# Final normalisation: output scaling shared between VectorE and GpSimd, with ScalarE preparing the operands

A Trainium2 kernel in raw Bass, reviewed for correctness before it was run.

## The reference

~~~python
import jax, jax.numpy as jnp
from jax import lax
import numpy as np
D_MODEL = 1024
BATCH = 1
SEQ = 512
DEPTH = 2
GRID_W = 64
CTX_LEN = 256
MIX_WIDTH = D_MODEL
RET_WIDTH = MIX_WIDTH // 2
RET_HEADS = 8
RET_HEAD_DIM = RET_WIDTH // RET_HEADS
FOURIER_WIDTH = MIX_WIDTH // 4
FOURIER_GROUPS = 4
CONV_WIDTH = MIX_WIDTH // 4
CONV_GROUPS = 4
CHUNK = 128
ROPE_BASE = 10000.0
FFN_HIDDEN = ((8 * D_MODEL // 3 + 127) // 128) * 128
EPS = 1e-6
Q0 = 0
K0 = Q0 + RET_WIDTH
V0 = K0 + RET_WIDTH
G0 = V0 + RET_WIDTH
F0 = G0 + RET_WIDTH
CB0 = F0 + FOURIER_WIDTH
CC0 = CB0 + CONV_WIDTH
CH0 = CC0 + CONV_WIDTH
IN_WIDTH = CH0 + CONV_WIDTH
kernel_name = 'hybrid_retention_fourier_shortconv_dit'
def rmsnorm(x, g=None):
    xf = x.astype(jnp.float32)
    y = xf * lax.rsqrt(jnp.mean(xf * xf, axis=-1, keepdims=True) + EPS)
    if g is not None:
        y = y * g.astype(jnp.float32)
    return y.astype(x.dtype)
def dwconv3(x, w):
    xp = jnp.pad(x, ((0, 0), (1, 1), (0, 0)))
    return xp[:, :-2] * w[0] + xp[:, 1:-1] * w[1] + xp[:, 2:] * w[2]
def axial_rope(T):
    rows = T // GRID_W
    row = jnp.repeat(jnp.arange(rows, dtype=jnp.float32), GRID_W)
    col = jnp.tile(jnp.arange(GRID_W, dtype=jnp.float32), rows)
    n_freq = RET_HEAD_DIM // 4
    freq = ROPE_BASE ** (-jnp.arange(n_freq, dtype=jnp.float32) / n_freq)
    ang = jnp.concatenate([row[:, None] * freq, col[:, None] * freq], axis=-1)
    return jnp.cos(ang)[None, :, None, :], jnp.sin(ang)[None, :, None, :]
def apply_rope(t, cos, sin):
    half = t.shape[-1] // 2
    t1, t2 = t[..., :half], t[..., half:]
    return jnp.concatenate([t1 * cos - t2 * sin, t1 * sin + t2 * cos], axis=-1)
def _to_chunks(t):
    B, T, H, d = t.shape
    return t.reshape(B, T // CHUNK, CHUNK, H, d)
def _state_decay(log_decay):
    i = jnp.arange(CHUNK, dtype=jnp.float32)
    zeta = jnp.exp(log_decay[:, None] * (CHUNK - 1.0 - i))
    return zeta, jnp.exp(log_decay * CHUNK)
def _chunk_states(kc, vc, log_decay, init):
    zeta, chunk_decay = _state_decay(log_decay)
    u = jnp.einsum('bnjhd,hj,bnjhe->nbhde', kc, zeta, vc)
    def step(state, u_n):
        return chunk_decay[None, :, None, None] * state + u_n, state
    final, prev = lax.scan(step, init, u)
    return prev, final
def retention_scan(q, k, v, log_decay, init):
    B, T, H, d = q.shape
    i = jnp.arange(CHUNK, dtype=jnp.float32)
    diff = i[:, None] - i[None, :]
    intra = jnp.where(diff >= 0, jnp.exp(log_decay[:, None, None] * jnp.maximum(diff, 0.0)), 0.0)
    xi = jnp.exp(log_decay[:, None] * (i + 1.0))
    qc, kc, vc = _to_chunks(q), _to_chunks(k), _to_chunks(v)
    scores = jnp.einsum('bnihd,bnjhd->bnhij', qc, kc) * intra
    o_intra = jnp.einsum('bnhij,bnjhe->bnihe', scores, vc)
    prev, final = _chunk_states(kc, vc, log_decay, init)
    o_cross = jnp.einsum('bnihd,hi,nbhde->bnihe', qc, xi, prev)
    return (o_intra + o_cross).reshape(B, T, H, d), final
def fourier_mix(f):
    B, T, Cf = f.shape
    fg = f.astype(jnp.float32).reshape(B, T, FOURIER_GROUPS, Cf // FOURIER_GROUPS)
    out = jnp.fft.fft2(fg, axes=(1, 3), norm='ortho').real
    return out.reshape(B, T, Cf).astype(f.dtype)
def _heads(a, B, T):
    return a.astype(jnp.float32).reshape(B, T, RET_HEADS, RET_HEAD_DIM)
def token_mixers(p, log_decay_f, log_decay_b, init_f, init_b, conv_w, rope):
    B, T, _ = p.shape
    q = _heads(p[..., Q0:K0], B, T)
    k = _heads(p[..., K0:V0], B, T) * RET_HEAD_DIM ** -0.5
    v = _heads(p[..., V0:G0], B, T)
    if rope is not None:
        cos, sin = rope
        q = apply_rope(q, cos, sin)
        k = apply_rope(k, cos, sin)
    o_f, s_f = retention_scan(q, k, v, log_decay_f, init_f)
    o_b, s_b = retention_scan(q[:, ::-1], k[:, ::-1], v[:, ::-1], log_decay_b, init_b)
    o = o_f + o_b[:, ::-1]
    o = o * lax.rsqrt(jnp.mean(o * o, axis=-1, keepdims=True) + EPS)
    ret = o.reshape(B, T, RET_WIDTH).astype(p.dtype) * jax.nn.silu(p[..., G0:F0])
    four = fourier_mix(p[..., F0:CB0])
    conv = p[..., CB0:CC0] * dwconv3(p[..., CC0:CH0] * p[..., CH0:IN_WIDTH], conv_w)
    return jnp.concatenate([ret, four, conv], axis=-1), s_f, s_b
def conv_ffn(h, w_up, w_conv, w_down):
    u = dwconv3(h @ w_up, w_conv)
    val, gate = jnp.split(u, 2, axis=-1)
    return (val * jax.nn.silu(gate)) @ w_down
def setup_inputs(seed: int = 0) -> dict:
    key = jax.random.key(seed)
    ks = jax.random.split(key, 14)
    f32 = jnp.float32
    def nrm(k, shape, scale):
        return jax.random.normal(k, shape, f32) * scale
    base = np.log(2.0 ** (5.0 + np.arange(RET_HEADS)) - 1.0).astype(np.float32)
    return {
        'x': nrm(ks[0], (BATCH, SEQ, D_MODEL), 1.0),
        'c': nrm(ks[1], (BATCH, D_MODEL), 1.0),
        'ctx': nrm(ks[2], (BATCH, CTX_LEN, D_MODEL), 1.0),
        'c_ctx': nrm(ks[3], (D_MODEL,), 1.0),
        'w_mod': nrm(ks[4], (DEPTH, D_MODEL, 6 * D_MODEL), D_MODEL ** -0.5),
        'b_mod': nrm(ks[5], (DEPTH, 6 * D_MODEL), 0.02),
        'w_in': nrm(ks[6], (DEPTH, D_MODEL, IN_WIDTH), D_MODEL ** -0.5),
        'ret_decay_logit': jnp.asarray(base) + nrm(ks[7], (DEPTH, 2, RET_HEADS), 0.1),
        'mix_conv_w': nrm(ks[8], (DEPTH, 3, CONV_WIDTH), 3 ** -0.5),
        'w_out': nrm(ks[9], (DEPTH, MIX_WIDTH, D_MODEL), MIX_WIDTH ** -0.5),
        'ffn_w_up': nrm(ks[10], (DEPTH, D_MODEL, 2 * FFN_HIDDEN), D_MODEL ** -0.5),
        'ffn_conv_w': nrm(ks[11], (DEPTH, 3, 2 * FFN_HIDDEN), 3 ** -0.5),
        'ffn_w_down': nrm(ks[12], (DEPTH, FFN_HIDDEN, D_MODEL), FFN_HIDDEN ** -0.5),
        'final_norm_g': 1.0 + nrm(ks[13], (D_MODEL,), 0.05),
    }
def reference(x, c, ctx, c_ctx, w_mod, b_mod, w_in, ret_decay_logit, mix_conv_w, w_out,
              ffn_w_up, ffn_conv_w, ffn_w_down, final_norm_g):
    B, T, _ = x.shape
    Bc, Lc, _ = ctx.shape
    rope = axial_rope(T)
    zero_state = jnp.zeros((Bc, RET_HEADS, RET_HEAD_DIM, RET_HEAD_DIM), jnp.float32)
    silu_c = jax.nn.silu(c)
    silu_cc = jax.nn.silu(c_ctx)
    for l in range(DEPTH):
        last = l == DEPTH - 1
        sh1, sc1, g1, sh2, sc2, g2 = jnp.split((silu_c @ w_mod[l] + b_mod[l])[:, None, :], 6, axis=-1)
        csh1, csc1, cg1, csh2, csc2, cg2 = jnp.split(silu_cc @ w_mod[l] + b_mod[l], 6)
        log_decay = jax.nn.log_sigmoid(ret_decay_logit[l].astype(jnp.float32))
        hc = rmsnorm(ctx) * (1 + csc1) + csh1
        if last:
            kv = hc @ w_in[l][:, K0:G0]
            kc = _heads(kv[..., :RET_WIDTH], Bc, Lc) * RET_HEAD_DIM ** -0.5
            vc = _heads(kv[..., RET_WIDTH:], Bc, Lc)
            st_f = _chunk_states(_to_chunks(kc), _to_chunks(vc), log_decay[0], zero_state)[1]
            st_b = _chunk_states(_to_chunks(kc[:, ::-1]), _to_chunks(vc[:, ::-1]), log_decay[1], zero_state)[1]
        else:
            y_c, st_f, st_b = token_mixers(hc @ w_in[l], log_decay[0], log_decay[1],
                                           zero_state, zero_state, mix_conv_w[l], None)
        hx = rmsnorm(x) * (1 + sc1) + sh1
        y_x, _, _ = token_mixers(hx @ w_in[l], log_decay[0], log_decay[1],
                                 st_f, st_b, mix_conv_w[l], rope)
        x = x + g1 * (y_x @ w_out[l])
        x = x + g2 * conv_ffn(rmsnorm(x) * (1 + sc2) + sh2, ffn_w_up[l], ffn_conv_w[l], ffn_w_down[l])
        if not last:
            ctx = ctx + cg1 * (y_c @ w_out[l])
            ctx = ctx + cg2 * conv_ffn(rmsnorm(ctx) * (1 + csc2) + csh2, ffn_w_up[l], ffn_conv_w[l], ffn_w_down[l])
    return rmsnorm(x, final_norm_g)
_drawn_inputs = setup_inputs
def setup_inputs(seed=0):
    import zlib
    import numpy as np
    out = dict(_drawn_inputs(seed))
    spreads = {}
    factors = {}
    for name, (base, spread) in spreads.items():
        noise = np.random.default_rng([zlib.crc32(name.encode()), seed]).standard_normal(out[name].shape)
        drawn = base * np.exp(spread * noise) if base else spread * noise
        out[name] = __import__('jax').numpy.asarray(drawn.astype(out[name].dtype))
    for name, factor in factors.items():
        out[name] = (out[name] * factor).astype(out[name].dtype)
    return out
~~~

## The kernel before

This version passed the check below.

Parts that the change does not touch are left out, as marked.

~~~python
import concourse.bass as bass
from concourse import mybir
from concourse.alu_op_type import AluOpType as ALU
import numpy as np
P = 128
T, C = 512, 256
TC = T + C
D = 1024
KB = D // P
DEPTH = 2
H, HD = 8, 64
HB = H * HD // P
CH = 128
NLC, NCC = T // CH, C // CH
FB = 256 // P
FG = 64
HID = 2816
NHB = HID // P
GROUPS = [8, 7, 7]
HALF = TC // 2
BANK = 512
EPS = 1e-6
GRID_W = 64
ROPE_BASE = 10000.0
SH1, SC1, G1, SH2, SC2, G2 = range(6)
START_SLOTS = 6
CG = 32
def start_place(b):
    return b if b < START_SLOTS else b - START_SLOTS + 2
Y_ORDER = [6, 7, 0, 1, 2, 3, 4, 5]
NLF = NLC // 2
def dft_slabs(layer):
    return NLF + (NCC if layer == 0 else 0)
def stream_plan():
    at, plan = 0, {}
    for l in range(DEPTH):
        for name, n in (("kvq", 3 * HB), ("cch", 2 * FB), ("cbf", 2 * FB), ("g", HB),
                        ("dft", dft_slabs(l)), ("out", KB)):
            plan[l, name] = at
            at += n
        for g, n in enumerate(GROUPS):
            plan[l, "up", g] = at
            at += 2 * n
# ... lines 44 to 47 left out
PLAN = stream_plan()
K_SLABS, V_SLABS, Q_SLABS = [0, 1, 2, 4], [3, 5, 7, 9], [6, 8, 10, 11]
def k_slab(l, j):
    return PLAN[l, "kvq"] + K_SLABS[j]
def v_slab(l, j):
    return PLAN[l, "kvq"] + V_SLABS[j]
def q_slab(l, j):
    return PLAN[l, "kvq"] + Q_SLABS[j]
def slab_blocks(s):
    for l in range(DEPTH):
        for g, n in enumerate(GROUPS):
            if PLAN[l, "down", g] <= s < PLAN[l, "down", g] + KB:
                return n
    return KB
def narrow(s):
    return PLAN[0, "dft"] + NLF <= s < PLAN[0, "dft"] + NLF + NCC
def pair_uses(s):
    return (s - sum(dft_slabs(l) for l in range(DEPTH) if PLAN[l, "dft"] < s)) // 2
MOD_ORDER = ([(0, k, b) for k in (SC1, SH1, G1, SH2, SC2, G2) for b in range(KB)]
             + [(1, k, b) for k in (SC1, SH1, G1, SH2, SC2, G2) for b in range(KB)])
MOD_START = 2 * KB
NORMS = ["n2_0", "n1_1", "n2_1", "final"]
def group_tokens(a, b):
    return (b - a) // (P // CG)
def norm_parts(name):
    return [(0, 0, T), (1, T, TC)] if name in NORMS[:2] else [(0, 0, C), (0, C, T)]
POOL_LOWS = ([5, 6, 7], [1, 3, 5])
POOL_LOWS_ALL = sum(len(ks) for ks in POOL_LOWS)
HIGH_LAG, LOW_LAG = 1, 6
SUMS_BEHIND, ROOTS_BEHIND = (0, 3), (0, 7)
NT = 5
def pool_lows_before(name, part, k):
    return POOL_LOWS_ALL * NORMS.index(name) + part * len(POOL_LOWS[0]) + len([j for j in POOL_LOWS[part] if j < k])
def low_ready(norms, pool_low, name, part, k):
    if k in POOL_LOWS[part]:
        return pool_low, pool_lows_before(name, part, k) + 1
    first = part * (KB - len(POOL_LOWS[0]))
    return norms[name]["h_ready"], first + len([j for j in range(k + 1) if j not in POOL_LOWS[part]])
MODS_UNIT = [2, 2, 2, 2, 4, 4, 0, 0]
MODS_SLAB = {2: 2, 6: 2, 7: 2, 9: 2, 10: 2, 11: 2, 12: 2, 13: 2}
MODS_KVQ = sum(MODS_UNIT)
MODS_FIRST_OUT = [2, 2, 2, 2]
MODS_LAST = 2
MODS_AT = {PLAN[0, "up", g] + 2 * i + 1: 1 for g in (0, 1) for i in range(GROUPS[g])}
MODS_AT.update({PLAN[0, "down", g] + j: n for g, pair in ((0, (2, 2)), (1, (2, 1)), (2, (2, 1)))
                for j in range(KB - 2 * (g == 2)) for n in (pair[j % 2],)})
EARLY_LOWS = KB - FB
VALUES_EARLY = 2
KEYS_EARLY = 4
MIXER_LEAD = KB
MIXER_TAIL = 4
STATE_SHARE = 2
MOD_KIND = [SC1, SH1, G1, SH2, SC2, G2]
# ... lines 101 to 131 left out
def build_program(nc, io):
    fp32, f32r = mybir.dt.float32, mybir.dt.float32r
    ACT = mybir.ActivationFunctionType
# ... lines 135 to 177 left out
    Y = at("Y", [P, KB, TC], work)
# ... lines 179 to 187 left out
    vz_early = [at(f"vz_early{i}", [P, H, HD], work + 16384 + 2048 * i) for i in range(4)]
    qxi = at("qxi", [P, 2, HB, CH], work + 88064)
    c_b = at("c_b", [P, 2, D], work + 67584)
    mod_slot = [at(f"mod_slot{i}", [P, D], work + 75776 + 4096 * i) for i in range(2)]
    rot = [at(f"rot{i}", [P, T], work + 83968 + 2048 * i) for i in range(2)]
    eb = at("eb", [P, 2, 4, CH], work + 88064)
    G_hi = at("G_hi", [P, NLC, 4 * P], work + 24576, f32r)
    G_lo = at("G_lo", [P, NLC, 4 * P], work + 32768, f32r)
    sg = [at(f"sg{i}", [P, TC], work + 61440 + 3072 * i) for i in range(2)]
    hid_hi = at("hid_hi", [P, max(GROUPS), TC], work, f32r)
    hid_lo = at("hid_lo", [P, max(GROUPS), TC], work + 24576, f32r)
    tv = at("tv", [P, TC], work + 49152)
    tg = at("tg", [P, TC], work + 52224)
    expo = at("expo", [P, 6, CH], work + 55296)
    sq = [at(f"sq{i}", [P, TC], work + 61440 + 3072 * i) for i in range(2)]
    nt = [at(f"nt{i}", [P, TC], work + 83968 + 3072 * i) for i in range(2)]
    nt_ring = nt + [tv, tg, at("nt4", [P, TC], work + 24576 + 3072 * (KB - 1))]
    fin = at("fin", [P, KB, T], work)
    sq_sum = at("sq_sum", [P, TC], work + 58368)
    sq_ring = [sq_sum, sq[0], sq[1], nt[0]]
    start_slot = [at(f"start_slot{i}", [P, KB, 2 * P], work + 8192 * i) for i in range(START_SLOTS)]
    start_rows = [at(f"start_rows{i}", [P, 2 * P], work + 49152 + 1024 * i) for i in range(2)]
    c_cols = at("c_cols", [P, KB, CG], work + 51200)
    pair = [nc.alloc_psum_tensor(f"pair{i}", [P, 1024], fp32) for i in range(2)]
    aux_all = nc.alloc_psum_tensor("aux", [P, 2048], fp32)
    aux01, aux23 = aux_all[:, 0:1024], aux_all[:, 1024:2048]
    one_of_each = aux_all[:, :].rearrange("p (b i) -> p b i", b=4)[:, :, 0:CH]
    def aux(i):
        return aux_all[:, i * 512:i * 512 + 512]
    middle = pair[0][:, 1022:1024]
    def v_bank(c):
        return pair[1][:, c * 4 * P:(c + 1) * 4 * P] if c < 2 else aux(c - 2)
    def vz(n, d):
        return vz_early[2 * n + d] if n < VALUES_EARLY else vz_late[d]
    V_ORDER = [0, 1, 4, 5, 2, 3]
    def key_bank(c):
        return aux((c + 2) % 4)
# ... lines 225 to 233 left out
    def by_block(bank):
        return bank.rearrange("p (b i) -> p b i", b=HB)
    sem = nc.alloc_semaphore
    def vec(name, i):
        return vecs[:, vec_at[name] + i:vec_at[name] + i + 1]
    def vec_dyn(name, i):
# ... lines 240 to 247 left out
    half_done = [sem(f"half_slab_done{i}") for i in range(2)]
    drained = [sem(f"pair_drained{i}") for i in range(2)]
    c_loaded, c_ready = sem("c_loaded"), sem("c_ready")
    x_loaded = [sem(f"x_loaded{i}") for i in range(4)]
    consts_loaded = sem("consts_loaded")
    c_cols_loaded, first_loaded = sem("c_cols_loaded"), sem("first_consts_loaded")
    start_loaded = [sem(f"start_mods_loaded{i}") for i in range(8)]
    start_used, start_rows_ready = sem("start_weights_used"), sem("start_rows_ready")
    start_turned, start_ready = sem("start_mods_turned"), sem("start_mods_ready")
    mod_loaded = [sem(f"mod_loaded{i}") for i in range(2)]
    mod_used, mods_ready = sem("mod_used"), sem("mods_ready")
    fills = sem("fills_done")
    out_ready, out_stored = sem("out_ready"), sem("out_stored")
    rot_loaded = [sem(f"rot_loaded{i}") for i in range(2)]
    ld_ready = sem("ld_ready")
    dve_chain = sem("dve_chain")
    S = []
    for l in range(DEPTH):
        names = ["decay_exp", "decay_ready", "roped", "tr_done", "v_moved", "k_moved", "conv_done", "mid_ready", "vz_ready",
                 "u_done", "state_ready", "qxi_ready", "scores_done", "St_ready", "o_done", "o_copied", "osq_ready",
                 "hsum_done", "hrs_ready", "hrinv_ready", "hbc_done", "o_ready", "G_done", "G_hi_ready", "G_split",
                 "four_ready", "y_ready", "y_hi", "y_split", "tv_ready", "tg_ready", "silu_ready",
                 "p_ready", "hid_hi_ready", "hid_ready"] + (["x1_ctx", "x2_ctx"] if l == 0 else [])
        S.append({n: sem(f"{n}_{l}") for n in names})
    norms = {n: {k: sem(f"{k}_{n}") for k in ("sq_ready", "sq_added", "nt_ready", "hi_ready", "h_ready")
                 + (("sums_done", "rs_ready", "rinv_ready", "rbc_ready", "odd_sq_ready", "sq_summed")
                        if n == "n1_0" else ())}
             for n in ["n1_0"] + NORMS}
    pool_low, shifted = sem("h_low_by_gpsimd"), sem("shift_added")
    for k in ("sums_done", "rs_ready", "rinv_ready", "rbc_ready"):
        shared = sem(f"{k}_parts")
        for n in NORMS:
            norms[n][k] = shared
    def layer_cols(l):
        return [(0, 0, T), (1, T, TC)] if l == 0 else [(0, 0, T)]
    def drained_by(s):
        even = s - s % 2
        return drained[s % 2], pair_uses(even) + 1
    block = nc.Block()
    with block:
        @block.sync
        def _(sp):
            def load_slab(s, p):
                sp.dma_start(raw[p][:, :], io["slabs"][s, :, :]).then_inc(loaded[p], 16)
            def load_slabs(first, n):
                with sp.Fori(0, n) as i:
                    for p in range(2):
                        sp.wait_ge(split, 4 * (first + p - 1) + 8 * i)
                        load_slab(first + p + 2 * i, p)
            def load_mods(m, n):
                for j in range(m, m + n):
                    if j >= 2:
                        sp.wait_ge(mod_used, j - 1)
                    sp.dma_start(mod_slot[j % 2][:, :], io["mods"][j, :, :]).then_inc(mod_loaded[j % 2], 16)
            def load_x(j):
                sp.dma_start(x[:, 2 * j:2 * j + 2, :], io["x"][:, 2 * j:2 * j + 2, :]).then_inc(x_loaded[j], 16)
            def load_start(b):
                if b >= START_SLOTS:
                    sp.wait_ge(start_used, start_place(b) + 1)
                sp.dma_start(start_slot[start_place(b)][:, :, :], io["start_mods"][b, :, :, :])\
                    .then_inc(start_loaded[b], 16)
# ... lines 309 to 316 left out
            for dst, src in ((rope_cos[:, :], tab[:, 0:T]), (rope_sin[:, :], tab[:, T:2 * T]),
                             (expo[:, :, :].rearrange("p a b -> p (a b)"), tab[:, 2 * T:2 * T + 6 * CH]),
                             (chan[:, :], tab[:, 1792:2048])):
                sp.dma_start(dst, src).then_inc(consts_loaded, 16)
            m = 0
            for s in range(2, 3 * HB + 2):
                sp.wait_ge(split, 4 * (s - 1))
                load_slab(s, s % 2)
                if s == 2:
                    for i, name in enumerate(("c", "c_ctx")):
                        sp.dma_start(c_b[:, i, :], io[name].to_broadcast([P, D])).then_inc(c_loaded, 16)
                load_mods(m, MODS_SLAB.get(s, 0))
                m += MODS_SLAB.get(s, 0)
# ... lines 330 to 332 left out
            for s in range(PLAN[0, "dft"] + NLF, PLAN[0, "out"] + 2):
                sp.wait_ge(split, 4 * (s - 1))
                if narrow(s):
                    sp.dma_start(raw[s % 2][:, 0:4 * P], io["slabs"][s, :, 0:4 * P]).then_inc(loaded[s % 2], 16)
                else:
                    load_slab(s, s % 2)
            sp.wait_ge(S[0]["o_ready"], NLC + NCC)
            load_mods(m, MODS_FIRST_OUT[0])
            m += MODS_FIRST_OUT[0]
            for i in range(KB // 2):
                for p in range(2):
                    s = PLAN[0, "out"] + 2 + 2 * i + p
                    sp.wait_ge(split, 4 * (s - 1))
                    load_slab(s, p)
                    if i + 1 < KB // 2:
                        load_mods(m, MODS_FIRST_OUT[i + 1] // 2)
                        m += MODS_FIRST_OUT[i + 1] // 2
            for s in range(PLAN[0, "up", 0] + 2, PLAN[1, "kvq"] + 2):
                sp.wait_ge(split, 4 * (s - 1))
                load_slab(s, s % 2)
                load_mods(m, MODS_AT.get(s - 2, 0))
                m += MODS_AT.get(s - 2, 0)
            def swap(src, slab, unit):
                p = unit % 2
                sp.wait_ge(*drained_by(slab))
                if unit >= 2:
                    sp.wait_ge(S[1]["roped"], unit - 1)
                for g in range(4):
                    a, b = 32 * g, 32 * (g ^ 1)
                    sp.dma_start(rot[p][a:a + 32, :], src[b:b + 32]).then_inc(rot_loaded[p], 16)
            kv, last = PLAN[1, "kvq"], q_slab(1, HB - 1) + 4
            units = {k_slab(1, j): (kT[:, j, 0:T], j) for j in range(HB)}
            units.update({q_slab(1, j): (Y[:, j, 0:T], HB + j) for j in range(HB)})
            for s in range(kv + 2, last):
                sp.wait_ge(split, 4 * (s - 1))
                load_slab(s, s % 2)
                if s in (kv + 3, kv + 5):
                    load_mods(m, MODS_LAST)
                    m += MODS_LAST
                if s - 3 in units:
                    swap(units[s - 3][0], s - 3, units[s - 3][1])
            assert MOD_START + m == n_mod
            s = last
            if s % 2:
                sp.wait_ge(split, 4 * (s - 1))
                load_slab(s, 1)
                s += 1
            load_slabs(s, (PLAN["end"] - s) // 2)
            for part, (_, a, b) in enumerate(norm_parts("final")):
                for k in range(KB):
                    sp.wait_ge(out_ready, KB * part + k + 1)
                    sp.dma_start(io["out"][k, :, a:b], fin[:, k, a:b]).then_inc(out_stored, 16)
            sp.wait_ge(out_stored, 16 * 2 * KB)
        @block.gpsimd
        def _(pool):
            nc.gpsimd.memset(eps[:, :], EPS).then_inc(fills, 1)
            nc.gpsimd.memset(ones[:, :], 1.0).then_inc(fills, 1)
            pool.wait_ge(fills, 2)
            def split_half(s, half):
                if half and narrow(s):
                    return
                p, n = s % 2, s // 2
                a, b = (0, 4 * P) if half == 0 else (4 * P, slab_blocks(s) * P)
                if half == 0:
                    pool.wait_ge(loaded[p], 16 * (n + 1))
                if n and half == 0 and not narrow(s - 2):
                    pool.wait_ge(half_done[p], n)
                elif n:
                    pool.wait_ge(done, s - 1)
                nc.gpsimd.tensor_scalar(w_hi[p][:, a:b], raw[p][:, a:b], 1.0, 1.0, ALU.mult, ALU.mult).then_inc(split, 1)
                pool.wait_ge(split, 4 * s + 2 * half + 1)
                nc.gpsimd.tensor_tensor(w_lo[p][:, a:b], raw[p][:, a:b], w_hi[p][:, a:b].bitcast(fp32),
                                        ALU.subtract).then_inc(split, 3 if narrow(s) else 1)
            def lows(name):
                for part, (_, a, b) in enumerate(norm_parts(name)):
                    for k in POOL_LOWS[part]:
                        n = KB * part + k
                        pool.wait_ge(norms[name]["hi_ready"], n + 1)
                        nc.gpsimd.tensor_tensor(h_lo[:, k, a:b], nt_ring[n % NT][:, a:b], h_hi[:, k, a:b].bitcast(fp32),
                                                ALU.subtract).then_inc(pool_low, 1)
            behind = {PLAN[0, "up", 0] + 2: "n2_0", PLAN[1, "kvq"] + 2: "n1_1", PLAN[1, "up", 0] + 2: "n2_1"}
            for s in range(PLAN["end"]):
                if s in behind:
                    lows(behind[s])
                for half in range(2):
                    split_half(s, half)
        @block.scalar
        def _(act):
            tab = io["tables"]
            act.dma_start(c_cols[:, :, :], io["c_cols"]).then_inc(c_cols_loaded, 16)
            for dst, src in ((vecs[:, :], io["vecs"]), (ident_small[:, :], tab[:, 2048:2048 + P + 172])):
                act.dma_start(dst, src).then_inc(first_loaded, 16)
            act.wait_ge(c_cols_loaded, 16)
            nc.scalar.activation(c_cols[:, :, :], c_cols[:, :, :], ACT.Silu).then_inc(c_ready, 1)
            act.wait_ge(fills, 2)
            def decays(l):
                s, o = S[l], l * 24
                if l:
                    act.wait_ge(S[0]["hid_ready"], NHB)
                act.wait_ge(consts_loaded, 16 * (4 + l))
                act.wait_ge(ld_ready, 3)
                for d, dst in ((0, mask), (1, eb)):
                    for hh in range(H):
                        nc.scalar.activation(dst[:, hh % 2, hh // 2, :], expo[:, 2 * d, :], ACT.Exp,
                                             scale=ld[:, o + 8 * d + hh:o + 8 * d + hh + 1]).then_inc(s["decay_exp"], 1)
                for d in range(2):
                    for b in range(HB):
                        q = o + 16 + 4 * d + b
                        nc.scalar.activation(xi[:, d, b, :], expo[:, 4 + d, :], ACT.Exp, scale=ld[:, q:q + 1])\
                            .then_inc(s["decay_exp"], 1)
                    nc.scalar.activation(zeta[:, d, :], ld[:, o + 8 * d:o + 8 * d + 8], ACT.Exp,
                                         scale=small[:, 2 + d:3 + d]).then_inc(s["decay_exp"], 1)
                for d in range(2):
                    r = slice(HD * d, HD * d + HD)
                    nc.scalar.activation(cdec[r, :], ld[r, o + 8 * d:o + 8 * d + 8], ACT.Exp, scale=float(CH))\
                        .then_inc(s["decay_exp"], 1)
            def move_start_rows(b):
                act.wait_ge(start_used, b + 1)
                if b >= 2:
                    act.wait_ge(start_turned, b - 1)
                nc.scalar.activation(start_rows[b % 2][:, :], aux(0)[:, 0:2 * P], ACT.Copy).then_inc(start_rows_ready, 1)
            def norm(name, ncol, l, sh, x_ready):
                s = norms[name]
                nc.scalar.activation(root_probe[:, :], eps[:, :], ACT.Sqrt)
# ... lines 457 to 469 left out
                for k in range(KB):
                    for st, a, b in cols:
                        act.wait_ge(s["nt_ready"], len(cols) * k + st + 1)
                        nc.scalar.activation(h_hi[:, k, a:b], nt[k % 2][:, a:b], ACT.Identity,
                                             bias=mod(l, st, sh, k)).then_inc(s["hi_ready"], 1)
                    if k == 0:
                        move_start_rows(1)
                    if k + 2 < KB:
                        move_start_rows(k + 2)
            def norm_in_parts(name, first, sh, x_ready):
                s, l, at_ = norms[name], 0 if name == "n2_0" else 1, 2 * NORMS.index(name)
                (_, _, mid), (_, _, ncol) = parts = norm_parts(name)
                def square(k, a, b):
                    if k >= 3:
# ... lines 484 to 486 left out
                def root(part):
                    w = group_tokens(*parts[part][1:])
                    act.wait_ge(s["sums_done"], at_ + part + 1)
                    nc.scalar.activation(roots[:, part, 0:w], aux(3)[:, part * P:part * P + w], ACT.Sqrt,
                                         bias=eps[:, 0:1], scale=1.0 / D).then_inc(s["rs_ready"], 1)
                def high(part, k):
                    st, a, b = parts[part]
                    n = KB * part + k
                    act.wait_ge(s["nt_ready"], n + 1)
                    made = nt_ring[n % NT][:, a:b]
                    if k in POOL_LOWS[part]:
                        nc.scalar.activation(made, made, ACT.Identity, bias=mod(l, st, sh, k)).then_inc(shifted, 1)
                        act.wait_ge(shifted, pool_lows_before(name, part, k) + 1)
                        nc.scalar.activation(h_hi[:, k, a:b], made, ACT.Copy).then_inc(s["hi_ready"], 1)
                        return
                    nc.scalar.activation(h_hi[:, k, a:b], made, ACT.Identity, bias=mod(l, st, sh, k))\
                        .then_inc(s["hi_ready"], 1)
                for k in range(KB - 2):
                    x_ready(k)
                    if k == 0:
                        nc.scalar.activation(root_probe[:, :], eps[:, :], ACT.Sqrt)
                    square(k, 0, ncol)
                for k in (KB - 2, KB - 1):
                    act.wait_ge(part_added, at_ + k - (KB - 3))
                    square(k, 0, mid)
                act.wait_ge(*drained_by(first + KB - 2))
                square(KB - 2, mid, ncol)
                root(0)
                if sh is not None:
                    high(0, 0)
                    high(0, 1)
                act.wait_ge(*drained_by(first + KB - 1))
                square(KB - 1, mid, ncol)
                if sh is None:
                    root(1)
                    return
                high(0, 2)
                high(0, 3)
                root(1)
                for part in range(2):
                    for k in range(4 * (1 - part), KB):
                        high(part, k)
            def x_after(first_slab, ctx):
                def ready(k):
                    act.wait_ge(*drained_by(first_slab + k))
                    if ctx is not None:
                        act.wait_ge(ctx[0], ctx[1] + k + 1)
                return ready
            for l in range(DEPTH):
                s = S[l]
                cols = layer_cols(l)
                nlat = cols[-1][2]
                if l == 0:
                    norm("n1_0", TC, 0, SH1, lambda k: act.wait_ge(x_loaded[k // 2], 16))
                else:
                    norm_in_parts("n1_1", PLAN[0, "down", 2], SH1, x_after(PLAN[0, "down", 2], (S[0]["x2_ctx"], 2 * KB)))
                def copy_out(slab, dst, ncol):
# ... lines 544 to 546 left out
                    nc.scalar.activation(dst if by_stream else halves(dst, ncol),
                                         pair[p][:, 0:ncol] if by_stream else in_halves(p, ncol), ACT.Copy)\
                        .then_inc(drained[p], 1)
                def swap(src, slab, unit):
# ... lines 551 to 566 left out
                def move_keys(first, last):
                    for c in range(first, last):
                        act.wait_ge(s["tr_done"], c + 1)
                        nc.scalar.activation(ktok[:, c, :], key_bank(c), ACT.Copy).then_inc(s["k_moved"], 1)
                for j in range(HB):
                    copy_out(k_slab(l, j), kT[:, j, :], TC)
                    if l == 0 and j == 0:
                        act.wait_ge(ld_ready, 1)
                        nc.scalar.activation(ldt[:, 0, :], ldt[:, 1, :], ACT.Exp, scale=-1.0).then_inc(ld_ready, 1)
                    if l == 0:
                        swap(kT[:, j, 0:T], k_slab(l, j), j)
# ... lines 578 to 629 left out
                def output_hi(k):
# ... lines 631 to 634 left out
                    elif k == 6:
                        act.wait_ge(s["conv_done"], FB)
                        act.wait_ge(done, PLAN[l, "g"] + HB)
                    nc.scalar.activation(h_hi[:, k, 0:nlat], Y[:, k, 0:nlat], ACT.Copy).then_inc(s["y_hi"], 1)
                for n in range(dft_slabs(l)):
                    act.wait_ge(s["G_done"], n + 1)
                    nc.scalar.activation(G_hi[:, n, :], aux(n % 2), ACT.Copy).then_inc(s["G_hi_ready"], 1)
                    if n < 2:
                        gate(2 + n)
# ... lines 644 to 653 left out
                for g, n in enumerate(GROUPS):
                    s0 = PLAN[l, "up", g]
                    def hidden(i, first):
# ... lines 657 to 662 left out
                        if not first:
                            act.wait_ge(s["hid_ready"], u + i)
                        w = (l * 2 * NHB + u) * 3 + 1 + 3 * i
                        nc.scalar.activation(kept(tv), made(0), ACT.Copy, scale=vec_dyn("ffnw", w))\
                            .then_inc(s["tv_ready"], 1)
                        act.wait_ge(done, s0 + 2 + 2 * i)
                        nc.scalar.activation(kept(tg), made(1), ACT.Copy,
                                             scale=vec_dyn("ffnw", w + 3 * NHB)).then_inc(s["tg_ready"], 1)
                        act.wait_ge(drained[1], pair_uses(s0) + 1 + i)
                        nc.scalar.activation(tg[:, 0:nlat], tg[:, 0:nlat], ACT.Silu).then_inc(s["silu_ready"], 1)
                        act.wait_ge(s["p_ready"], u + 1 + i)
                        nc.scalar.activation(hid_hi[:, i, 0:nlat], tv[:, 0:nlat], ACT.Copy)\
# ... lines 675 to 681 left out
        def _(dve):
            steps = [0]
            def chain(ins, base=None):
                steps[0] += 1
                ins.then_inc(dve_chain, 1)
                dve.wait_ge(dve_chain, steps[0] if base is None else base + steps[0])
            def mod_dots(slab, col, acc, used, scratch=aux01):
                for st in range(2):
# ... lines 690 to 732 left out
            def add_square(name, ncol, p, k):
# ... lines 734 to 737 left out
                nc.vector.tensor_tensor(sq_sum[:, 0:ncol], sq_sum[:, 0:ncol], sq[p][:, 0:ncol], ALU.add)\
                    .then_inc(s["sq_added"], 1)
            def norm(name, ncol, l, sc, sh):
                s = norms[name]
                cols = [(0, 0, T)] + ([(1, T, TC)] if ncol == TC else [])
# ... lines 743 to 750 left out
                for _, a, b in cols:
                    w = group_tokens(a, b)
                    nc.vector.reciprocal(both_roots[:, at_:at_ + w], both_roots[:, at_:at_ + w]).then_inc(s["rinv_ready"], 1)
                    at_ += w
                if name == "n1_0":
                    dve.wait_ge(first_loaded, 16 * 2)
                def first_mods(b):
# ... lines 758 to 764 left out
                    dve.wait_ge(start_ready, 2 * b + 2)
                def scale(k):
                    if name == "n1_0":
                        first_mods(k)
                    for st, a, b in cols:
                        if k == 0:
                            dve.wait_ge(s["rbc_ready"], st + 1)
                        nc.vector.scalar_tensor_tensor(nt[k % 2][:, a:b], aux23[:, a:b], mod(l, st, sc, k),
                                                       x[:, k, a:b], ALU.mult, ALU.mult).then_inc(s["nt_ready"], 1)
                if sc is None:
                    for k in range(KB):
                        nc.vector.scalar_tensor_tensor(fin[:, k, :], aux23[:, 0:T], vec("fng", k), x[:, k, 0:T],
                                                       ALU.mult, ALU.mult).then_inc(out_ready, 1)
                    return
                def low(k):
                    for st, a, b in cols:
                        dve.wait_ge(s["hi_ready"], len(cols) * k + st + 1)
                        nc.vector.scalar_tensor_tensor(h_lo[:, k, a:b], nt[k % 2][:, a:b], mod(l, st, sh, k),
                                                       h_hi[:, k, a:b].bitcast(fp32), ALU.add, ALU.subtract)\
                            .then_inc(s["h_ready"], 1)
                for k in range(KB):
                    if k > 1:
                        dve.wait_ge(s["h_ready"], len(cols) * (k - 1))
                    scale(k)
                    low(k)
            def norm_in_parts(name, first, kind, sc, sh, mods=None, mods_in=None):
# ... lines 791 to 799 left out
                def add_part(k, part, n):
                    _, a, b = parts[part]
                    dve.wait_ge(s["sq_ready"], n)
                    dve.wait_ge(s["sq_added"], KB - 3 + part)
                    nc.vector.tensor_tensor(sq_sum[:, a:b], sq_sum[:, a:b], sq[k % 2][:, a:b], ALU.add)\
                        .then_inc(s["sq_added"], 1)
                def invert(part):
                    w = group_tokens(*parts[part][1:])
                    dve.wait_ge(s["rs_ready"], at_ + part + 1)
                    nc.vector.reciprocal(roots[:, part, 0:w], roots[:, part, 0:w]).then_inc(s["rinv_ready"], 1)
                def scale(part, k):
                    st, a, b = parts[part]
                    if k == 0:
                        dve.wait_ge(s["rbc_ready"], at_ + part + 1)
                    n = KB * part + k
                    if n >= NT:
                        dve.wait_ge(*low_ready(norms, pool_low, name, (n - NT) // KB, (n - NT) % KB))
                    nc.vector.scalar_tensor_tensor(nt_ring[n % NT][:, a:b], aux(2 + part)[:, 0:b - a], mod(l, st, sc, k),
                                                   x[:, k, a:b], ALU.mult, ALU.mult).then_inc(s["nt_ready"], 1)
                def low(part, k):
                    st, a, b = parts[part]
                    dve.wait_ge(s["hi_ready"], KB * part + k + 1)
                    nc.vector.scalar_tensor_tensor(h_lo[:, k, a:b], nt_ring[(KB * part + k) % NT][:, a:b], mod(l, st, sh, k),
                                                   h_hi[:, k, a:b].bitcast(fp32), ALU.add, ALU.subtract)\
                        .then_inc(s["h_ready"], 1)
                def finish(part, k):
                    _, a, b = parts[part]
                    if k == 0:
                        dve.wait_ge(s["rbc_ready"], at_ + part + 1)
                    nc.vector.scalar_tensor_tensor(fin[:, k, a:b], aux(2 + part)[:, 0:b - a], vec("fng", k), x[:, k, a:b],
                                                   ALU.mult, ALU.mult).then_inc(out_ready, 1)
                for k in (KB - 2, KB - 1):
                    if mods is not None:
                        dve.wait_ge(mod_loaded[k % 2], 16 * ((mods + k) // 2 + 1))
                        mod_dots(mod_slot[k % 2][:, :], MOD_START + mods + k, k % 2, mod_used)
                    if k == KB - 2:
                        add_square(name, ncol, (k - 1) % 2, k - 1)
                    dve.wait_ge(part_done, at_ + k - (KB - 3))
                    update(k, 0, part_added)
                add_part(KB - 2, 0, KB - 1)
                if mods_in is not None:
                    mods_in()
                dve.wait_ge(done, first + KB - 1)
                update(KB - 2, 1, drained[0])
                add_part(KB - 2, 1, KB + 1)
                invert(0)
                if sc is None:
                    finish(0, 0)
                else:
                    for k in range(3):
                        scale(0, k)
                dve.wait_ge(done, first + KB)
                update(KB - 1, 1, drained[1])
                if sc is None:
                    for k in range(1, 5):
                        finish(0, k)
# ... lines 856 to 878 left out
            for l in range(DEPTH):
# ... lines 880 to 969 left out
                for item in mixer_plan(l):
# ... lines 971 to 988 left out
                    if item[0] == "state":
                        n_state += 1
                        dve.wait_ge(s["u_done"], n_state)
                        U = aux(3).rearrange("p (h e) -> p h e", h=H)
# ... lines 993 to 1116 left out
                for g, n in enumerate(GROUPS):
                    s0 = PLAN[l, "up", g]
                    def hidden_block(i, base, by_stream):
# ... lines 1120 to 1145 left out
                        nc.vector.tensor_tensor(hid_lo[:, i, 0:nlat], tv[:, 0:nlat],
                                                hid_hi[:, i, 0:nlat].bitcast(fp32), ALU.subtract)\
                            .then_inc(s["hid_ready"], 1)
                    if l == 0:
                        for i in range(n):
# ... lines 1151 to 1174 left out
        def _(pe):
# ... lines 1176 to 1276 left out
            def part_sums(name, part):
                s = norms[name]
                _, a, b = norm_parts(name)[part]
                for i, (buf, wait) in enumerate(((sq_sum, (s["sq_added"], KB - 2 + part)),
                                                 (sq[1], (s["sq_ready"], KB + 2 * part)))):
                    pe.wait_ge(*wait)
# ... lines 1283 to 1293 left out
            def part_roots(name, part):
                s = norms[name]
                _, a, b = norm_parts(name)[part]
                pe.wait_ge(s["rinv_ready"], 2 * NORMS.index(name) + part + 1)
                w = group_tokens(a, b)
                spread(aux(2 + part), roots[:, part, 0:w], w).then_inc(s["rbc_ready"], 1)
            def slabs_into_norm(first, order, hi, lo, cols, ready, name, free, turns=None):
                rest = (order, hi, lo, cols, ready)
# ... lines 1302 to 1310 left out
                for p in range(2):
                    pe.wait_ge(part_added, at_ + p + 1)
                    for n in range(len(order)):
                        if p and n == 4:
# ... lines 1315 to 1344 left out
            def spread_roots(name, ncol):
                s = norms[name]
                at_ = 0
                for part, (_, a, b) in enumerate(layer_cols(0)):
                    w = group_tokens(a, b)
                    pe.wait_ge(s["rinv_ready"], part + 1)
                    spread(aux(2 + part), both_roots[:, at_:at_ + w], w).then_inc(s["rbc_ready"], 1)
                    at_ += w
            pe.wait_ge(fills, 2)
# ... lines 1354 to 1583 left out
def tables():
# ... lines 1585 to 1590 left out
    row, colm = np.repeat(np.arange(rows), GRID_W), np.tile(np.arange(GRID_W), rows)
    ang = np.concatenate([row[:, None] * freq, colm[:, None] * freq], axis=-1).T
    parts.append(np.tile(np.cos(ang), (4, 1)))
    parts.append(np.tile(np.concatenate([-np.sin(ang), np.sin(ang)]), (2, 1)))
    scale = HD ** -0.5
    parts += [np.maximum(diff, 0), (diff >= 0) * scale, np.maximum(-diff, 0), (diff <= 0) * scale]
    parts += [np.tile(i + 1, (P, 1)), np.tile(CH - i, (P, 1))]
# ... lines 1598 to 1623 left out
def kernel(x, c, ctx, c_ctx, w_mod, b_mod, w_in, ret_decay_logit, mix_conv_w, w_out, ffn_w_up, ffn_conv_w,
# ... lines 1625 to 1676 left out
    io = {k[3:]: nc.dram_tensor(k, v.shape, mybir.dt.from_np(v.dtype), kind="ExternalInput").ap()
          for k, v in arrays.items()}
    io["out"] = nc.dram_tensor("out", (KB, P, T), mybir.dt.float32, kind="ExternalOutput").ap()
# ... lines 1680 to 1684 left out
~~~

## The change

The closing RMSNorm leaves all sixteen output multiplications to VectorE at the tail of the kernel. This version gives blocks 1, 3 and 5 of each token half to GpSimd, which is idle once the last weight slab is split. ScalarE multiplies those blocks of `x` by the norm gain in advance, into buffers that are dead by then. It later copies the spread inverse roots from PSUM to SBUF, so GpSimd needs only one SBUF multiply per block, and the store loop waits on whichever engine makes each block.

~~~diff
--- before.py
+++ after.py
@@ -65,8 +65,9 @@
     return (s - sum(dft_slabs(l) for l in range(DEPTH) if PLAN[l, "dft"] < s)) // 2
 MOD_ORDER = ([(0, k, b) for k in (SC1, SH1, G1, SH2, SC2, G2) for b in range(KB)]
              + [(1, k, b) for k in (SC1, SH1, G1, SH2, SC2, G2) for b in range(KB)])
 MOD_START = 2 * KB
+GPSIMD_LAST = ([1, 3, 5], [1, 3, 5])
 NORMS = ["n2_0", "n1_1", "n2_1", "final"]
 def group_tokens(a, b):
     return (b - a) // (P // CG)
 def norm_parts(name):
@@ -202,8 +203,10 @@
     sq = [at(f"sq{i}", [P, TC], work + 61440 + 3072 * i) for i in range(2)]
     nt = [at(f"nt{i}", [P, TC], work + 83968 + 3072 * i) for i in range(2)]
     nt_ring = nt + [tv, tg, at("nt4", [P, TC], work + 24576 + 3072 * (KB - 1))]
     fin = at("fin", [P, KB, T], work)
+    gain = [tv, tg, at("gain2", [P, TC], work + 55296)]
+    inverse = at("inverse", [P, T], work + 67584)
     sq_sum = at("sq_sum", [P, TC], work + 58368)
     sq_ring = [sq_sum, sq[0], sq[1], nt[0]]
     start_slot = [at(f"start_slot{i}", [P, KB, 2 * P], work + 8192 * i) for i in range(START_SLOTS)]
     start_rows = [at(f"start_rows{i}", [P, 2 * P], work + 49152 + 1024 * i) for i in range(2)]
@@ -273,8 +276,9 @@
                  + (("sums_done", "rs_ready", "rinv_ready", "rbc_ready", "odd_sq_ready", "sq_summed")
                         if n == "n1_0" else ())}
              for n in ["n1_0"] + NORMS}
     pool_low, shifted = sem("h_low_by_gpsimd"), sem("shift_added")
+    gained, inverse_copied, pool_out = sem("x_times_gain"), sem("inverse_roots_copied"), sem("out_by_gpsimd")
     for k in ("sums_done", "rs_ready", "rinv_ready", "rbc_ready"):
         shared = sem(f"{k}_parts")
         for n in NORMS:
             norms[n][k] = shared
@@ -379,9 +383,12 @@
                 s += 1
             load_slabs(s, (PLAN["end"] - s) // 2)
             for part, (_, a, b) in enumerate(norm_parts("final")):
                 for k in range(KB):
-                    sp.wait_ge(out_ready, KB * part + k + 1)
+                    if k in GPSIMD_LAST[part]:
+                        sp.wait_ge(pool_out, 3 * part + GPSIMD_LAST[part].index(k) + 1)
+                    else:
+                        sp.wait_ge(out_ready, (KB - 3) * part + len([j for j in range(k + 1) if j not in GPSIMD_LAST[part]]))
                     sp.dma_start(io["out"][k, :, a:b], fin[:, k, a:b]).then_inc(out_stored, 16)
             sp.wait_ge(out_stored, 16 * 2 * KB)
         @block.gpsimd
         def _(pool):
@@ -415,8 +422,13 @@
                 if s in behind:
                     lows(behind[s])
                 for half in range(2):
                     split_half(s, half)
+            pool.wait_ge(gained, len(GPSIMD_LAST[0]))
+            for part, (_, a, b) in enumerate(norm_parts("final")):
+                pool.wait_ge(inverse_copied, part + 1)
+                for n, k in enumerate(GPSIMD_LAST[part]):
+                    nc.gpsimd.tensor_tensor(fin[:, k, a:b], gain[n][:, a:b], inverse[:, a:b], ALU.mult).then_inc(pool_out, 1)
         @block.scalar
         def _(act):
             tab = io["tables"]
             act.dma_start(c_cols[:, :, :], io["c_cols"]).then_inc(c_cols_loaded, 16)
@@ -505,8 +517,12 @@
                     x_ready(k)
                     if k == 0:
                         nc.scalar.activation(root_probe[:, :], eps[:, :], ACT.Sqrt)
                     square(k, 0, ncol)
+                if sh is None:
+                    act.wait_ge(S[1]["hid_ready"], NHB)
+                    for n, k in enumerate(GPSIMD_LAST[0]):
+                        nc.scalar.activation(gain[n][:, 0:T], x[:, k, 0:T], ACT.Copy, scale=vec("fng", k)).then_inc(gained, 1)
                 for k in (KB - 2, KB - 1):
                     act.wait_ge(part_added, at_ + k - (KB - 3))
                     square(k, 0, mid)
                 act.wait_ge(*drained_by(first + KB - 2))
@@ -514,12 +530,19 @@
                 root(0)
                 if sh is not None:
                     high(0, 0)
                     high(0, 1)
+                def copy_inverse(part):
+                    act.wait_ge(s["rbc_ready"], at_ + part + 1)
+                    _, a, b = parts[part]
+                    nc.scalar.activation(inverse[:, a:b], aux(2 + part)[:, 0:b - a], ACT.Copy).then_inc(inverse_copied, 1)
+                if sh is None:
+                    copy_inverse(0)
                 act.wait_ge(*drained_by(first + KB - 1))
                 square(KB - 1, mid, ncol)
                 if sh is None:
                     root(1)
+                    copy_inverse(1)
                     return
                 high(0, 2)
                 high(0, 3)
                 root(1)
@@ -823,8 +846,10 @@
                                                    h_hi[:, k, a:b].bitcast(fp32), ALU.add, ALU.subtract)\
                         .then_inc(s["h_ready"], 1)
                 def finish(part, k):
                     _, a, b = parts[part]
+                    if k in GPSIMD_LAST[part]:
+                        return
                     if k == 0:
                         dve.wait_ge(s["rbc_ready"], at_ + part + 1)
                     nc.vector.scalar_tensor_tensor(fin[:, k, a:b], aux(2 + part)[:, 0:b - a], vec("fng", k), x[:, k, a:b],
                                                    ALU.mult, ALU.mult).then_inc(out_ready, 1)
~~~

## The check

The check is the build for the chip, then a run in the instruction-level simulator with its race detector on. The run must end, and the outputs must be finite and agree with the reference within bounds. The ways it can end:

A. it passes
B. a data race: two accesses to the same memory (SBUF, PSUM or DRAM) that nothing orders, a PSUM bank conflict among them
C. a semaphore race: a wait that different increments can meet, or an increment or clear that is not ordered with a wait and can change what the wait sees
D. deadlock or hang: instructions wait on each other for ever, whether the build finds the cycle, the simulator stops, or the run times out
E. NaN or inf turns up in an output or on the way
F. wrong values: finite, but they differ from the reference by more than the check allows
G. a read of memory that was never written or still holds another tile's data, or an access out of bounds
H. the build refuses the kernel: no space, an operand or instruction that the hardware rules do not allow, or a check of the builder such as low-precision accumulation
I. the chip stops the program with an error

## The review, before the run

**`fin` over `hid_hi`.** This is the riskiest place. Both start at `work`. `fin` block k covers bytes 2048k on; `hid_hi` block i covers 3072i on. VectorE makes only `finish(0, 0)` before `dve.wait_ge(done, first + KB)`. GpSimd has no such wait: it goes on `gained` and `inverse_copied`, the latter behind `rbc_ready`.

- The matmuls that may still be pending are the second token half of the last slab. They read columns 256:512 of blocks 0 to 6, bytes 3072i+1024 to 3072i+2048.
- GpSimd's first-half writes are:
  - k=1, bytes 2048–3072: block 0, columns 512:768, unused in layer 1.
  - k=3, bytes 6144–7168: block 2, columns 0:256, already consumed.
  - k=5, bytes 10240–11264: block 3, columns 256:512. This is a true overlap.
- `part_roots(name, 0)` needs `rinv_ready`. VectorE's `invert(0)` gives that only after `dve.wait_ge(done, first + KB - 1)`, so the spread falls in the p=1 pass or later.
- The only insertion visible in that pass is `if p and n == 4`. With natural block order, block 3 has been read by then, and TensorE completes in order. Blocks 4 to 6 do not meet any first-half write by GpSimd.
- The body of that loop is not shown, so this rests partly on inference.
- Second-half writes follow `part_sums(name, 1)`, which needs every update of x, so all matmuls are over.
- Writes and VectorE reads of `hid_hi` are ordered by ScalarE's `act.wait_ge(S[1]["hid_ready"], NHB)` before `gained`.

**PSUM.** ScalarE's `copy_inverse` and VectorE's `finish` both wait for the same `rbc_ready` and read `aux(2 + part)` together. They are two reads, so there is no data hazard. The Trainium skill's PSUM page says that reads by two engines on one bank and quadrant also collide on silicon. A detector that models that would report it; one that looks for conflicts with a write would not. TensorE's later writes go to the pair banks or to `aux(3)`. `aux(3)` is copied only after its own spread.

**Gain buffers.** `tv` and `tg` are last used by the final hidden block, and `hid_ready` ≥ 22 covers those uses. `gain2` lies on `expo` (55296–58368), below `sq_sum`; its readers in the decays precede the FFN. ScalarE reads `x` blocks 1, 3 and 5 after `x_ready(0..5)`, so they are final. `sq_ring` does not touch these buffers.

**`inverse`.** It takes 67584–69632, inside `c_b`. The modulation dots that read `c_b` end in layer 1's early slabs, before `hid_ready` in VectorE's order. The two halves are disjoint.

**Counts.**
- `gained` reaches 3 and GpSimd waits for 3.
- `inverse_copied` reaches 1, then 2.
- `pool_out` reaches 6; the store waits for 1–3, then 4–6.
- `out_ready` gets 5 per half. The expression gives 1,2,3,4,5 for k=0,2,4,6,7, plus 5 in the second half.
- The shared `rbc_ready` stands at 6 before this norm, so waits for 7 and 8 are right.

**Deadlock.** `copy_inverse(0)` now makes ScalarE wait for the spread before `square(KB - 1, mid, ncol)`. TensorE cannot need that square first: VectorE already waited for the same spread in `finish(0, 0)` before `update(KB - 1, 1, drained[1])`, and that version passed. GpSimd's new work comes after all its splits. The early `return` in `finish` skips the `rbc_ready` wait only for k in {1,3,5}, and that wait sits at k=0.

**Rules and numerics.** GpSimd's operands are all SBUF fp32. `ACT.Copy` with a per-partition scale is already used in the FFN. Regrouping to (x·g)·r changes only rounding. All slices read are fully written. Three more semaphores bring the visible total to about 150 of the 256 on the core, of which some are reserved.

**Least trust:** the shared `aux(2 + part)` reads, then the k=5 write over `hid_hi` block 3.

Chances: A 76%, B 13%, C 1%, D 2%, E 0.5%, F 1.5%, G 0.5%, H 5%, I 0.5%.

Forecast: A

## The result

The version failed with a data race.

~~~text
PsumBankConflict: PSUM bank conflict (core 0): Activation READ(aux) and the earlier DVE READ(aux) both use PSUM bank 6, partitions 0-31, and nothing orders them: the earlier instruction is DVE instruction #1417 and engine Activation is only synchronized with DVE instructions through #1416. Two engines may not access one 2048-byte PSUM bank within the same 32-partition quadrant at the same time, reads included and whether or not their bytes overlap (here partitions 0-127 on DVE and 0-127 on Activation): the bank is one single-ported RAM per partition and the hardware does not arbitrate. On trn2 the NEFF runs to completion and NRT reports TRAINIUM_NC_ERROR_TYPE_PSUM_COLLISION (NRT_EXEC_COMPLETED_WITH_ERR, code 1004), a colliding read can return corrupted data and a colliding Activation or DVE write is mostly dropped; measured for every pairing of a PE write, an Activation read or write and a DVE read or write in one block, clean across quadrants and across banks. Order the two with a semaphore wait, or put them on different banks. (neuron-cc's scheduler fences such pairs, in a pass concourse does not run; Tile serializes the accesses to each PSUM bank.)
Prior Instruction I-6115 : DVE TensorScalarPtr wait:S[rbc_ready_parts]>=7 out=[dt.float32@fin_113_set:[[4096, 128], [1, 256]]] in=[dt.float32@aux_set+1024:[[2048, 128], [1, 256]], dt.float32@vecs_69_set+372:[[428, 128], [1, 1]], dt.float32@x_49_set:[[6144, 128], [1, 256]]] op0=AluOpType.mult reverse0=False op1=AluOpType.mult reverse1=False apply_transpose=False is_tensor_scalar_addr=False is_scalar_tensor_tensor=True is_tensor_tensor_scan=False negate_second_output=False  update:S[out_ready]++1
Current Instruction I-3567 : ACT Activation wait:S[rbc_ready_parts]>=7 out=[dt.float32@inverse_115_set:[[512, 128], [1, 256]]] in=[dt.float32@aux_set+1024:[[2048, 128], [1, 256]], 0, 1, 0] func=ActivationFunctionType.Copy  update:S[inverse_roots_copied]++1
~~~

## Why

The fault lies in the new `copy_inverse` on ScalarE:

`act.wait_ge(s["rbc_ready"], at_ + part + 1)`
`nc.scalar.activation(inverse[:, a:b], aux(2 + part)[:, 0:b - a], ACT.Copy).then_inc(inverse_copied, 1)`

VectorE's `finish` reads the same PSUM tile, `aux(2 + part)[:, 0:b - a]`, behind the same wait, `dve.wait_ge(s["rbc_ready"], at_ + part + 1)`.

**Which bank.** The two `pair` tensors hold 1024 fp32 columns each, two banks apiece, so they fill banks 0 to 3. `aux` fills banks 4 to 7, and `aux(2)` starts at column 1024. That is the tool's "bank 6", with `aux_set+1024` as the input of both instructions.

**Which instructions.** `NORMS.index("final")` is 3, so the `at_` that fits the code is 6, and part 0 waits for 7. Both printed instructions carry `S[rbc_ready_parts]>=7`. The VectorE one writes `fin` at offset 0 and reads `x` at offset 0, which is `finish(0, 0)`. The ScalarE one updates `inverse_roots_copied`, which is `copy_inverse(0)`.

**Why nothing orders them.**
1. VectorE runs `invert(0)`, which raises `rinv_ready`.
2. TensorE waits for that, spreads the roots into `aux(2)`, and raises `rbc_ready` to 7.
3. That one increment releases both readers.

Through this chain ScalarE knows that `invert(0)` has finished, but not `finish(0, 0)`, the next VectorE instruction in the code. This fits the message: ScalarE is synchronised through #1416, and the conflicting read is #1417. In the other direction, VectorE never waits for `inverse_copied`; only GpSimd does. The rule the tool states counts reads and ignores byte overlap, so two unordered readers of one bank and quadrant are a conflict.

The same hole remains later. `finish(0, 2)` and `finish(0, 4)` also read bank 6, and no printed wait puts them after `copy_inverse(0)`. Part 1 has the same shape on `aux(3)`, where `copy_inverse(1)` faces the second-half `finish` calls. The report names only the first pair.

**Repair (not run).** In `finish`, under `if k == 0:`, wait for the copy as well:

`dve.wait_ge(inverse_copied, part + 1)`

The copy itself waits for `rbc_ready`, so this wait implies the old one. VectorE then reads the bank only after ScalarE has finished with it, for every later `finish` of that part. This orders the two accesses in time, so it would cure the collision and not only quiet the checker.

For part 0 it adds no cycle in the printed code. Before `copy_inverse(0)`, the printed waits of ScalarE and TensorE on VectorE's work are for work that VectorE issues before `finish(0, 0)`. For part 1, VectorE's order is partly in the omitted lines, so freedom from deadlock there is inferred. The price is that VectorE's first multiplication of each half waits for one ScalarE copy.

The gain buffers, GpSimd's loop, the recounted `out_ready` and the `pool_out` waits do not cause this message.

**Not settled.** No repaired version is shown. The run reports one conflict, so it does not show that GpSimd's early writes to `fin` over `hid_hi`, or the final values, are right.

## On a chip

Yes, it could do harm on a chip. The Trainium skill's PSUM page measured ScalarE-read against VectorE-read on one bank and quadrant as raising `PSUM_COLLISION`, with status 1004 and mostly wrong data for the colliding readers, so `fin` or `inverse` could be corrupted. It needs the two reads to overlap in time; one increment releases both, which makes that likely, but no chip run is shown.

## The review in hindsight

The review found the exact pair and then forecast A. It noted the silicon collision rightly and then left the outcome to the checker: "A detector that models that would report it; one that looks for conflicts with a write would not." The step that went wrong is the weighing of these two: with B at 13%, it in effect took the second kind of detector as the likelier, and gave no grounds for that.

Two things already in hand pointed the other way. The PSUM page it cited counts read against read as a collision, and the check's own case B lists a PSUM bank conflict. With the rule known, what remained was to look for an order. The code shows none: `copy_inverse` and `finish` wait for the same `rbc_ready` value, and the only wait on `inverse_copied` is `pool.wait_ge(inverse_copied, part + 1)` on GpSimd. That suspicion was never closed by a line of code.

Its "Least trust" line did put the shared `aux(2 + part)` reads first, which was right. The review nonetheless opened with `fin` over `hid_hi` as the riskiest place, a question this run does not settle.

## What to carry to other kernels

When a change gives a PSUM tile a second reader on another engine, treat the two reads as a conflict on that bank and quadrant until a wait orders them, even if neither writes. Two engines released by the same increment are ordered after the producer, but that increment does not order them against each other. Look for a wait by one reader on the other's completion, and repeat the check for every later read of that bank and for each part of a split loop.
